# A change to a kernel

A Trainium2 kernel in Tile. Each change is traced through the code before it is run; then its result is given, and at the end why.

## The inputs

From the reference program:

~~~python
D_MODEL = 1024
BATCH = 1
SEQ = 512
DEPTH = 2
A_HEADS = 8
HEAD_DIM = 64
A_WIDTH = A_HEADS * HEAD_DIM
IDX_HEADS = 4
IDX_DIM = 64
TOPK_MAX = 256
Q_BLOCK = 128
ATTN_SCALE = HEAD_DIM ** -0.5
IDX_SCALE = (IDX_DIM ** -0.5) * (IDX_HEADS ** -0.5)
ROPE_THETA = 500000.0
ROT_DIM = HEAD_DIM // 4
B_HEADS = 4
B_DK = 32
B_DV = 64
B_KWIDTH = B_HEADS * B_DK
B_VWIDTH = B_HEADS * B_DV
GATE_RANK = 16
GATE_TAU = 16.0
CHUNK = 64
POOL_WINDOWS = (2, 4, 8, 16)
C_GROUPS = 4
C_GROUP_DIM = 64
C_WIDTH = C_GROUPS * C_GROUP_DIM
MIX_WIDTH = A_WIDTH + B_VWIDTH + C_WIDTH
SPLIT_SIZES = (
    A_WIDTH, A_WIDTH, A_WIDTH,
    IDX_HEADS * IDX_DIM, IDX_DIM, IDX_HEADS,
    B_KWIDTH, B_KWIDTH, B_VWIDTH, B_VWIDTH,
    GATE_RANK,
    C_WIDTH,
)
IN_WIDTH = sum(SPLIT_SIZES)
D_FF = 2816
CONV_WIDTH = 3
EPS = 1e-6
DEPTH_2 = 4
CTX_LEN = 256
GRID_W = 64
N_MIXERS = 3
N_SGU_LAYERS = (DEPTH_2 + 2) // 3
N_RWKV_LAYERS = (DEPTH_2 + 1) // 3
N_MLA_LAYERS = DEPTH_2 // 3
RMS_EPS = 1e-6
def setup_inputs(seed=0):
    out = dict(first_inputs(seed))
    for name, value in second_inputs(seed + 1).items():
        if name != "x":
            out[name + "_2"] = value
    return out
def setup_inputs(seed=0):
    import zlib
    import numpy as np
    out = dict(_drawn_inputs(seed))
    spreads = {}
    factors = {'b_gate': 8.0,
     'gla_norm_g': 5.362,
     'conv_b': 6.097,
     'ctx_2': 4.584,
     'c_ctx_2': 2.786,
     'sgu_gain_2': 8.0,
     'sgu_b_s_2': 8.0,
     'rwkv_w_lora1_2': 4.668,
     'rwkv_w_lora2_2': 4.92,
     'rwkv_a0_2': 8.0,
     'rwkv_k_k_2': 8.0,
     'rwkv_k_a_2': 8.0,
     'rwkv_ln_gain_2': 8.0,
     'rwkv_ln_bias_2': 8.0,
     'mla_q_norm_2': 8.0,
     'mla_kv_norm_2': 8.0,
     'mla_w_uq_2': 3.765,
     'mla_qk_gain_q_2': 8.0,
     'mla_qk_gain_k_2': 8.0}
    for name, (base, spread) in spreads.items():
        noise = np.random.default_rng([zlib.crc32(name.encode()), seed]).standard_normal(out[name].shape)
        drawn = base * np.exp(spread * noise) if base else spread * noise
        out[name] = __import__('jax').numpy.asarray(drawn.astype(out[name].dtype))
    for name, factor in factors.items():
        out[name] = (out[name] * factor).astype(out[name].dtype)
    return out
~~~

## The kernel

This version passes the check below. Parts that the changes do not touch are left out, as marked.

~~~python
# ... lines 1 to 5 stand in the diff
from concourse import mybir
from concourse.masks import make_identity
F32 = mybir.dt.float32
F32R = mybir.dt.float32r
I32 = mybir.dt.int32
U8 = mybir.dt.uint8
AF = mybir.ActivationFunctionType
ALU = mybir.AluOpType
AX = mybir.AxisListType
PSUM = bass.MemoryType.PSUM
D = 1024
KD = D // 128
S = 512
NCH = S // 128
C = 256
NEG = -1.0e30
class Net:
    def __init__(self, ctx, tc, ins):
        self.tc, self.nc, self.I = tc, tc.nc, ins
        nc = self.nc
        self.cp = ctx.enter_context(tc.tile_pool(name="cp", bufs=1))
# ... lines 27 to 29 left out
        self.ident = cp.tile([128, 128], F32, name="ident")
        make_identity(nc, self.ident)
# ... lines 32 to 43 left out
    def padded(self, pool, name, n):
        pads = [pool.tile([128, n + 8], F32, name=f"{name}{k}", bufs=1) for k in range(KD)]
# ... lines 46 to 49 left out
    def residual_tiles(self, pool, ctx_pool=None):
        if pool is not None:
            self.xpad, self.xT = self.padded(pool, "xT", S)
        if ctx_pool is not None:
            self.cpad, self.cT = self.padded(ctx_pool, "cT", C)
    @contextmanager
    def psum(self, na, nb, nw=0, nn=0):
        with ExitStack() as st:
            pool = lambda n, b: st.enter_context(self.tc.tile_pool(name=n, bufs=b, space=PSUM)) if b else None
            self.pa, self.pb, self.pw, self.pn = pool("pa", na), pool("pb", nb), pool("pw", nw), pool("pn", nn)
            yield
    def acc(self, shape=None):
        return self.pa.tile([128, 512], F32, tag="acc", name="acc")
    def wide(self):
        return self.pw.tile([128, 1024], F32, tag="wide", name="wide")
    def narrow(self):
        return self.pn.tile([128, 1024], F32, tag="narrow", name="narrow")
    def aux(self):
        return self.pb.tile([128, 512], F32, tag="aux", name="aux")
    def columns(self, name, parts, pool=None):
# ... lines 70 to 72 left out
        st = self.sp.tile([128, 128], F32, tag="colstage", name="colstage", bufs=1)
        at, where = 0, {}
        for key, cnt, ap in parts:
            nc.sync.dma_start(st[at:at + cnt, :], ap)
            where[key] = (at, cnt)
            at += cnt
        ps = self.aux()
        nc.tensor.transpose(ps[:, :n], st[:n, :], self.ident[:n, :n])
# ... lines 81 to 83 left out
    def wtile(self, srcs, kt, cols):
# ... lines 85 to 91 left out
        nc.scalar.copy(hi, raw)
# ... lines 93 to 105 left out
    def mm3(self, outs, w, h, first, last):
        mm = self.nc.tensor.matmul
        for n, (a, b) in enumerate(((w[0], h[0]), (w[0], h[1]), (w[1], h[0]))):
            for out, t0, t1 in outs:
                mm(out, lhsT=a, rhs=b[:, t0:t1], start=first and n == 0, stop=last and n == 2)
    def strip(self, outs, w, h, c0=0, m=128, first=True, last=True):
        for k, (hi, lo) in enumerate(w):
            self.mm3([(o[:m], t0, t1) for o, t0, t1 in outs], (hi[:, c0:c0 + m], lo[:, c0:c0 + m]), h[k],
                     first and k == 0, last and k == len(w) - 1)
# ... lines 115 to 118 left out
    def split(self, hi, lo, src, lo_eng=None):
        nc = self.nc
        nc.scalar.copy(hi, src)
        (lo_eng or nc.vector).tensor_tensor(lo, src, hi.bitcast(F32), ALU.subtract)
    def rsqrt(self, out, y, tmp_pool, w):
# ... lines 124 to 130 left out
        for _ in range(3):
# ... lines 132 to 135 left out
    def token_rs(self, tiles, width, pool, eps, nt, want_bc=True, tag=""):
# ... lines 137 to 139 left out
        for j, x in enumerate(tiles):
# ... lines 141 to 146 left out
        ps = self.aux()
# ... lines 148 to 157 left out
    def bcast_rows(self, rs, nt, pool, tag=""):
        nc = self.nc
        dg = pool.tile([128, nt, 128], F32, tag="t", name="rs_diag")
        nc.vector.tensor_tensor(dg, self.ident[:, None, :].to_broadcast([128, nt, 128]),
                                rs[:, :, None].to_broadcast([128, nt, 128]), ALU.mult)
        ps = self.aux()
# ... lines 164 to 167 left out
def load_tokens(net, src, nt, dst, pool):
    nc = net.nc
    st = []
    for c in range(nt):
        t = pool.tile([128, D], F32, tag=f"xst{c}", name="xst", bufs=1)
        nc.sync.dma_start(t, src[c * 128:(c + 1) * 128, :])
        st.append(t)
    for k in range(KD):
        ps = net.aux()
        for c in range(nt):
            nc.tensor.transpose(ps[:, c * 128:(c + 1) * 128], st[c][:, k * 128:(k + 1) * 128], net.ident)
        if k % 2:
            nc.scalar.copy(dst[k], ps[:, :nt * 128])
        else:
            nc.vector.tensor_copy(dst[k], ps[:, :nt * 128])
def store_tokens(net, src, nt, dst, pool):
    nc = net.nc
    for c in range(nt):
        o = pool.tile([128, D], F32, tag="ost", name="ost", bufs=2)
        for half in range(2):
            ps = net.aux()
            for j in range(4):
                k = half * 4 + j
                nc.tensor.transpose(ps[:, j * 128:(j + 1) * 128], src[k][:, c * 128:(c + 1) * 128], net.ident)
            if half:
                nc.scalar.copy(o[:, half * 512:half * 512 + 512], ps)
            else:
                nc.vector.tensor_copy(o[:, half * 512:half * 512 + 512], ps)
        nc.sync.dma_start(dst[c * 128:(c + 1) * 128, :], o)
# ... lines 197 to 200 left out
ROPE_THETA = 500000.0
# ... lines 202 to 211 left out
def rope_tables(net, cp):
    nc = net.nc
    inv = (np.float32(ROPE_THETA) ** (-(np.arange(0, 16, 2, dtype=np.float32)) / np.float32(16))).astype(np.float32)
# ... lines 215 to 219 left out
    for i in range(8):
        nc.vector.tensor_scalar(r[:, :, i:i + 1], pf[:, :, None], float(inv[i]), None, ALU.mult)
# ... lines 222 to 246 left out
class Block1:
    def __init__(self, net, cp):
        self.net, self.cp = net, cp
# ... lines 250 to 256 left out
        net, nc, cp = self.net, self.net.nc, self.cp
# ... lines 258 to 300 left out
        net, nc = self.net, self.net.nc
# ... lines 302 to 309 left out
    def layer(self, l, side=None):
        net, tc = self.net, self.net.tc
# ... lines 312 to 317 left out
    def attention(self, l, P, hp, ap):
        net, nc, I = self.net, self.net.nc, self.net.I
# ... lines 320 to 325 left out
        ps = net.acc()
# ... lines 327 to 329 left out
        ps = net.aux()
# ... lines 331 to 338 left out
        ps = net.aux()
# ... lines 340 to 366 left out
        def select():
            for i in range(1, NCH):
                L = (i + 1) * 128
                work = ap.tile([128, L], F32, name=f"work{i}", bufs=1)
                for h in range(IDX_H):
                    p0 = 64 * (h % 2)
# ... lines 373 to 422 left out
        def pooled_group():
            for j in range(2):
# ... lines 425 to 431 left out
                steps = ((1,), (1, 2)) if j == 0 else ((1, 2, 4), (1, 2, 4, 8))
# ... lines 433 to 449 left out
        def pooled_out():
            wpl = ap.tile([128, 2, 128], F32, name="wpl", bufs=1)
            nc.gpsimd.memset(wpl, 0.0)
            for g in range(4):
                p0 = 64 * (g % 2)
# ... lines 455 to 460 left out
                nc.vector.scalar_tensor_tensor(b, ps, P["ps"][:, j:j + 1], a.bitcast(F32), ALU.mult, ALU.subtract)
# ... lines 462 to 484 left out
    def softmax_attention(self, ap, qT, kT, v, bias, mix_tile):
        net, nc = self.net, self.net.nc
        units = [(pr, i, e) for pr in range(4) for i in range(NCH) for e in range(2)]
        def scores(pr, i, e):
            L = (i + 1) * 128
            p0 = 64 * e
# ... lines 491 to 502 left out
        def turned(s, sm, pr, i, e):
# ... lines 504 to 508 left out
            pt = net.acc()
# ... lines 510 to 515 left out
        def values(pT, pr, i, e):
            if (i, e) == (0, 0):
                po[pr] = net.aux()
            h = pr * 2 + e
            p0 = 64 * e
            for j in range(i + 1):
                nc.tensor.matmul(po[pr][p0:p0 + 64, i * 128:i * 128 + 128], lhsT=v[:, j, h * 64:h * 64 + 64],
                                 rhs=pT[:, j * 128:j * 128 + 128], start=(j == 0), stop=(j == i))
            if (i, e) == (NCH - 1, 1):
                a, b = mix_tile(pr)
                net.split(a, b, po[pr])
# ... lines 527 to 538 left out
    def gla(self, l, P, ap, tmp, idxT, qb, kb, vb, rb, mix_tile):
        net, nc, I = self.net, self.net.nc, self.net.I
# ... lines 541 to 544 left out
        ps = net.aux()
        nc.tensor.matmul(ps, lhsT=wg[64:80, :], rhs=idxT[64:80, :], start=True, stop=True)
# ... lines 547 to 557 left out
        A = [ap.tile([128, NCH, 128], F32, tag=f"gA{h}", name=f"gA{h}", bufs=1) for h in range(4)]
# ... lines 559 to 601 left out
        ps = net.aux()
# ... lines 603 to 606 left out
        st = None
        o = ap.tile([128, NCH, 256], F32, name="go", bufs=1)
        for c in range(NCH):
# ... lines 610 to 616 left out
            if c < NCH - 1:
                pu = net.aux()
                nc.tensor.matmul(pu[:, :256], lhsT=kdt[:, c * 128:c * 128 + 128], rhs=vb[:, c, :], start=True, stop=True)
                sn = ap.tile([128, 256], F32, tag="gst", name="gst", bufs=2)
# ... lines 621 to 646 left out
        net, nc, I = self.net, self.net.nc, self.net.I
# ... lines 648 to 683 left out
        for _ in side:
            pass
    def final_norm(self):
        net, nc = self.net, self.net.nc
        P = net.columns("fin", [("g", 8, net.I["final_norm_g"].rearrange("(r c) -> r c", c=128))])
        with net.tc.tile_pool(name="fin", bufs=3) as fp:
# ... lines 690 to 695 left out
class Block2:
    def __init__(self, net, cp, dram):
        self.net, self.cp, self.dram = net, cp, dram
# ... lines 699 to 718 left out
    def ada(self, i, pool):
        net, nc = self.net, self.net.nc
        W = net.I["ada_w_2"][i]
        m = self.mod[i] = self.cp.tile([128, 24, 2], F32, name=f"mod{i}")
        for g in range(6):
            ps = net.aux()
            for half in range(2):
                for q in range(2):
# ... lines 727 to 730 left out
                    for j in range(2):
                        p0 = 32 * (q * 2 + j)
# ... lines 733 to 745 left out
        net, nc = self.net, self.net.nc
# ... lines 747 to 768 left out
        for (ps, t0, t1), dst, j in zip(outs, (self.net.xT, self.net.cT), (0, 1)):
            nc.vector.scalar_tensor_tensor(dst[k], ps, m[:, 16 + k, j:j + 1], dst[k], ALU.mult, ALU.add)
    def sgu(self, i, j, with_ctx):
        net, nc, I = self.net, self.net.nc, self.net.I
# ... lines 773 to 854 left out
        net = self.net
# ... lines 856 to 869 left out
CH = 64
NS = (S + C) // CH
RK_EPS = 64e-5
DEC = -math.exp(-0.5)
def flip(ap, dim):
    a = [list(p) for p in ap.ap]
    st, n = a[dim]
    a[dim] = [-st, n]
    return bass.AP(tensor=ap.tensor, offset=ap.offset + st * (n - 1), ap=a)
def finish(gen):
    while True:
        try:
            next(gen)
        except StopIteration as e:
            return e.value
# ... lines 885 to 889 left out
def take(gen, n):
    for _ in range(n):
        if next(gen, gen) is gen:
            return
        yield
def weave(main, n, side):
    done = [0] * len(side)
    for i, _ in enumerate(main):
        for j, (g, m, *w) in enumerate(side):
            f0, f1 = w or (0.0, 1.0)
            while done[j] < m * min(1.0, ((i + 1) / n - f0) / (f1 - f0)):
                done[j] += 1
                next(g, None)
    for g, *_ in side:
        for _ in g:
            pass
class Rwkv:
    def __init__(self, b2, i):
        self.b2, self.net, self.i = b2, b2.net, i
        self.dp = b2.dram
# ... lines 910 to 914 left out
        self.ec = b2.cp.tile([128, KD, NS, 2], F32, name="rw_ec")
# ... lines 916 to 932 left out
    def head_scale(self, ap, sq, scale, eps, ps, wide):
        net, nc = self.net, self.net.nc
        n = NS // 2
        ps = ps()
# ... lines 937 to 946 left out
        nc.scalar.copy(rep, r[:, :, None].to_broadcast([128, 2 * n, 64]))
        yield
        w = wide()
        for c in range(n):
            o = w[c // 4][:, c % 4 * 128:c % 4 * 128 + 128] if isinstance(w, tuple) else w[:, c * 128:c * 128 + 128]
            nc.tensor.transpose(o, rep[:, 2 * c:2 * c + 2, :].rearrange("p e v -> p (e v)"), net.ident)
        yield
        return w if isinstance(w, tuple) else w[:, :2 * n * 64]
    def features(self):
        net, nc, I, i, tc = self.net, self.net.nc, self.net.I, self.i, self.net.tc
        b2, T = self.b2, S + C
        with tc.tile_pool(name="rwx", bufs=1) as xp:
            P = self.P = self.params(xp)
            m = b2.mod[i]
            xx = [xp.tile([128, T], F32, name=f"xx{k}") for k in range(KD)]
            for k in range(KD):
                nc.sync.dma_start(self.d["x"][k * 128:k * 128 + 128, :S], net.xT[k])
                nc.sync.dma_start(self.d["x"][k * 128:k * 128 + 128, S:], net.cT[k])
            hp = ((net.xT, net.xpad, S, 0), (net.cT, net.cpad, C, S))
            with tc.tile_pool(name="rwh", bufs=3) as ap:
                for j, (src, pad, n, t0) in enumerate(hp):
                    rs, bc = net.token_rs(src, D, ap, EPS, n // 128, tag=str(j))
                    for k in range(KD):
# ... lines 970 to 975 left out
            with tc.tile_pool(name="rwa", bufs=6) as ap:
# ... lines 977 to 987 left out
                nc.vector.memset(self.reset.rearrange("p (c t) -> p c t", t=CH)[:, :, 0:1], 0.0)
                w_in, l1, al1 = I["rwkv_w_in_2"][0], I["rwkv_w_lora1_2"][0], I["rwkv_a_lora1_2"][0]
                strips = 0
                for name, c in (("hw", 4), ("ha", 5), ("k", 1), ("r", 0), ("v", 2), ("z", 3)):
                    xs = []
                    for k in range(KD):
# ... lines 994 to 997 left out
                        for src, _, n, t0 in hp:
                            nc.vector.scalar_tensor_tensor(t[:, t0:t0 + n], xx[k][:, t0:t0 + n], mu, src[k], ALU.mult, ALU.add)
                        nc.scalar.copy(hi, t)
                        (nc.vector if c >= 4 and k % 2 else nc.gpsimd).tensor_tensor(lo, t, hi.bitcast(F32), ALU.subtract)
                        xs.append((hi, lo))
                    for f in range(1 if c >= 4 else KD):
                        if c >= 4:
                            src = (l1, al1)[c - 4]
                            hi, lo = net.wtile([(0, src[0]), (64, src[1])], KD, 128)
                            w = [(hi[:, k], lo[:, k]) for k in range(KD)]
# ... lines 1008 to 1018 left out
    def feature_out(self, name, f, ps):
        net, nc, ap = self.net, self.net.nc, self.ap
        rows = slice(f * 128, f * 128 + 128)
# ... lines 1022 to 1024 left out
        if name == "ha":
            nc.scalar.copy(self.ha, ps)
            return
        st = ap.tile([128, S + C], F32, tag="rst", name="rst", bufs=2)
# ... lines 1029 to 1031 left out
        else:
            nc.scalar.copy(st, ps)
        nc.sync.dma_start(self.d[name][rows, :], st)
        if name == "v":
            for d in range(2):
                src = st
                if d:
                    src = ap.tile([128, S + C], F32, tag="f", name="vflip")
                    nc.gpsimd.tensor_copy(src[:, :S], flip(st[:, :S], 1))
                    nc.gpsimd.tensor_copy(src[:, S:], flip(st[:, S:], 1))
                w = net.narrow()
                for c in range(NS // 2):
                    nc.tensor.transpose(w[:, c * 128:c * 128 + 128], src[:, c * 128:c * 128 + 128], net.ident)
                vt = ap.tile([128, NS // 2, 128], F32, tag="kq", name="vt", bufs=1)
                nc.scalar.copy(vt.rearrange("p c f -> p (c f)"), w[:, :S + C])
                for c0, n, r0 in ((0, 4, C), (4, 2, 0)):
                    nc.sync.dma_start(self.d["vt"][d, r0:r0 + n * 128, rows].rearrange("(c p) f -> p c f", p=128), vt[:, c0:c0 + n, :])
    def operands(self, f):
        net, nc, ap, P = self.net, self.net.nc, self.ap, self.P
        T = S + C
        rows = slice(f * 128, f * 128 + 128)
# ... lines 1053 to 1064 left out
        for dst, h, wl, b0 in ((th, self.hw, w2, 0), (ta, self.ha, a2, 16)):
            for t0, n in ((0, S), (S, C)):
# ... lines 1067 to 1069 left out
                for d in range(2):
                    nc.scalar.activation(dst[d][:, t0:t0 + n], ps[:, 512 * d:512 * d + n], AF.Tanh, scale=0.5, bias=col(self.hb, b0 + d * 8 + f))
        sq = tmp()
        nc.scalar.activation(sq, kt, AF.Square, scale=col(P["kk"], f))
        hs = finish(self.head_scale(ap, sq, 1.0, 1e-12, net.aux, net.narrow))
# ... lines 1075 to 1077 left out
        ch = lambda t: t.rearrange("p (s t) -> p s t", t=CH)
        for d in range(2):
            kd = ap.tile([128, T], F32, tag="kd", name="kd", bufs=2)
            kds.append(kd)
# ... lines 1082 to 1089 left out
            else:
                nc.vector.tensor_tensor_scan(flip(b, 1), self.reset, flip(ld, 1), 0.0, ALU.mult, ALU.add)
            nc.gpsimd.tensor_tensor(ld, b, ld, ALU.subtract)
            ar = ap.tile([128, NS, 2, CH], F32, tag="st_ar", name="st_ar", bufs=1)
            for t0, n, s0 in ((0, S, 4), (S, C, 0)):
                o = ar[:, s0:s0 + n // CH, 1]
                nc.scalar.activation(o if d == 0 else flip(flip(o, 1), 2), ch(b[:, t0:t0 + n]), AF.Exp)
            nc.vector.tensor_copy(self.ec[:, f, :, d], ar[:, :, 1, CH - 1])
            nc.scalar.activation(ld, ld, AF.Exp)
            nc.scalar.activation(b, b, AF.Exp, scale=-1.0)
            bk = ap.tile([128, NS, 2, CH], F32, tag="st_bk", name="st_bk", bufs=1)
            for t0, n, s0 in ((0, S, 4), (S, C, 0)):
                s1 = s0 + n // CH
                i_ = lambda t: ch(t[:, t0:t0 + n])
                o_ = lambda t: t if d == 0 else flip(flip(t, 1), 2)
                nc.vector.tensor_tensor(o_(ar[:, s0:s1, 0]), i_(ld), i_(kq), ALU.mult)
                nc.vector.tensor_tensor(o_(ar[:, s0:s1, 1]), o_(ar[:, s0:s1, 1]), i_(rt), ALU.mult)
                nc.vector.scalar_tensor_tensor(o_(bk[:, s0:s1, 0]), i_(ta[d]), 0.5, i_(b), ALU.mult, ALU.mult)
                nc.gpsimd.tensor_tensor(o_(bk[:, s0:s1, 1]), i_(kd), i_(b), ALU.mult)
            nc.sync.dma_start(self.d["ar"][d, rows, :], ar.rearrange("p s q t -> p (s q t)"))
            r0 = f * 128
            nc.sync.dma_start(self.d["bk"][d, r0:r0 + 64, :], bk[0:64].rearrange("p s q t -> p (s q t)"))
            dst = self.d["bk"][d, r0 + 64:r0 + 128, :].rearrange("p (s q t) -> p s q t", q=2, t=CH)
            for q in range(2):
                nc.sync.dma_start(dst[:, :, 1 - q, :], bk[64:128, :, q, :])
# ... lines 1115 to 1117 left out
    def bonus(self, f):
        net, nc, ap = self.net, self.net.nc, self.ap
        T = S + C
        rows = slice(f * 128, f * 128 + 128)
# ... lines 1122 to 1125 left out
        ps = net.narrow()
# ... lines 1127 to 1129 left out
        nc.sync.dma_start(self.d["bonus"][rows, :], v)
    def scan(self):
        net, nc, I, tc = self.net, self.net.nc, self.net.I, self.net.tc
        T = S + C
        for k in range(KD):
            nc.sync.dma_start(net.xT[k], self.d["x"][k * 128:k * 128 + 128, :S])
            nc.sync.dma_start(net.cT[k], self.d["x"][k * 128:k * 128 + 128, S:])
        with tc.tile_pool(name="rwk", bufs=1) as kp, tc.tile_pool(name="rwb", bufs=3) as ap, net.weight_pool(1, 1, 1):
            self.kp, self.ap = kp, ap
            P = self.P = self.params(kp)
            self.mask = kp.tile([128, 2, 64], F32, name="rmask")
            nc.gpsimd.memset(self.mask, 1.0)
            for e in range(2):
                for q, op in ((0, ALU.is_gt), (1, ALU.is_ge)):
                    v = self.mask[64 * e:64 * e + 64, q, :]
# ... lines 1145 to 1239 stand in the diff
        A = ap.tile([96, 32, 32], F32, tag="invA", name="invA", bufs=1)
        nc.sync.dma_start(A, cur["md"])
        Tm = ap.tile([96, 32, 32], F32, tag="invT", name="invT", bufs=1)
        eng = nc.gpsimd
        eng.memset(Tm, 0.0)
        eng.memset(bass.AP(tensor=Tm.tensor, offset=Tm.offset, ap=[list(Tm.ap[0]), [33, 32]]), 1.0)
        yield
        for j in range(31):
            n = 31 - j
            pr = ap.tile([96, 256], F32, tag="invP", name="invP", bufs=1)
            pv = pr[:, :n * (j + 1)].rearrange("p (i c) -> p i c", c=j + 1)
            eng.tensor_tensor(pv, A[:, j, j + 1:32][:, :, None].to_broadcast([96, n, j + 1]),
                              Tm[:, j, 0:j + 1][:, None, :].to_broadcast([96, n, j + 1]), ALU.mult)
            eng.tensor_tensor(Tm[:, j + 1:32, 0:j + 1], Tm[:, j + 1:32, 0:j + 1], pv, ALU.subtract)
            yield
# ... lines 1255 to 1261 stand in the diff
            nc.sync.dma_start(T1[64 * e:64 * e + 32], self.blocks(mt[1], e, 0))
            for h in range(2):
                q = 64 * e + 32 * h
                nc.sync.dma_start(TF[q:q + 32, :, 32 * h:32 * h + 32], self.blocks(mt[0], e, h))
            nc.gpsimd.memset(TF[64 * e + 32:64 * e + 64, :, 0:32], 0.0)
# ... lines 1267 to 1278 stand in the diff
            for e in range(2):
                bq = slice(64 * e + 32, 64 * e + 64)
                nc.scalar.copy(W[bq].rearrange("p a b -> p (a b)"), pw[bq, :256])
            yield
            pz = net.acc()
            for x in range(8):
                for e in range(2):
                    a, bq = slice(64 * e, 64 * e + 32), slice(64 * e + 32, 64 * e + 64)
                    nc.tensor.matmul(pz[a, x * 32:x * 32 + 32], lhsT=W[bq, x, :], rhs=TF[bq, g * 8 + x, 32:64],
                                     start=True, stop=True, tile_position=(64 * e + 32, 64 * e))
            yield
# ... lines 1290 to 1309 stand in the diff
        ps = cur["A", s] = self.net.aux()
        h = [slice(0, 64), slice(64, 128)]
        for d in range(2):
            for e in range(2):
                self.net.nc.tensor.matmul(ps[h[e], d * 64:d * 64 + 64], lhsT=G[h[1 - e], e, d, s % 4, 0, :], rhs=VU[h[1 - e], e, d, s % 4, :],
                                          start=d == 0, stop=s == 0, skip_group_check=True)
    def step(self, k, cur, s):
# ... lines 1317 to 1376 stand in the diff
        yield
        for p, t0, t1 in zip(ps, (0, S), (S, T)):
            nc.vector.tensor_tensor(y[:, t0:t1], y[:, t0:t1], p[:, :t1 - t0], ALU.subtract)
        yield
        sq = ap.tile([128, T], F32, tag="f", name="ysq")
        nc.scalar.activation(sq, y, AF.Square)
        yield
        hs = yield from self.head_scale(ap, sq, 1.0 / 64, RK_EPS, net.acc, lambda: (net.acc(), net.acc()))
        z, bonus = (ap.tile([128, T], F32, tag="f", name="ld_" + n) for n in "zb")
        nc.sync.dma_start(bonus, self.d["bonus"][rows, :])
        nc.sync.dma_start(z, self.d["z"][rows, :])
        for p, t0, t1 in zip(hs, (0, S), (S, T)):
            nc.vector.tensor_tensor(y[:, t0:t1], y[:, t0:t1], p[:, :t1 - t0], ALU.mult)
        yield
        nc.scalar.activation(y, y, AF.Identity, scale=col(P["lg"], k), bias=col(P["lb"], k))
        yield
        nc.gpsimd.tensor_tensor(y, y, bonus, ALU.add)
        yield
        nc.vector.scalar_tensor_tensor(y, y, 0.5, z, ALU.mult, ALU.mult)
        yield
        yh = ap.tile([128, T], F32R, tag="yh", name="yh", bufs=1)
        yl = ap.tile([128, T], F32R, tag="yl", name="yl", bufs=1)
        net.split(yh, yl, y, nc.gpsimd)
        yield
        for f in range(KD):
            if f % 4 == 0:
                hi, lo = net.wtile([(0, net.I["rwkv_w_out_2"][0][rows, f * 128:f * 128 + 512])], 1, 512)
            a, b = net.acc(), net.acc()
            outs = [(a, 0, S), (b[:, :C], S, T)]
            net.strip(outs, [(hi[:, 0], lo[:, 0])], [(yh, yl)], c0=f % 4 * 128)
            yield
            self.b2.residual(self.i, f, outs)
# ... lines 1409 to 1411 left out
NT2 = (S + C) // 128
def axial_tables():
    row = np.repeat(np.arange(S // 64, dtype=np.float32), 64)
    colp = np.tile(np.arange(64, dtype=np.float32), S // 64)
    inv = (np.float32(10000.0) ** (-np.arange(16, dtype=np.float32) / np.float32(16))).astype(np.float32)
    ang = np.concatenate([row[:, None] * inv, colp[:, None] * inv], axis=-1).astype(np.float32)
    f = lambda a: np.ascontiguousarray(np.tile(a.T.astype(np.float32), (4, 1)))
    return f(np.cos(ang)), f(np.sin(ang))
class Mla:
    def __init__(self, b2, i):
        self.b2, self.net, self.i = b2, b2.net, i
    def run(self):
        net, nc, I, tc = self.net, self.net.nc, self.net.I, self.net.tc
        i, T = self.i, S + C
# ... lines 1426 to 1428 left out
        with ExitStack() as es:
# ... lines 1430 to 1436 left out
            for j, n in enumerate(("mla_qk_gain_q_2", "mla_qk_gain_k_2")):
# ... lines 1438 to 1442 left out
            for b in range(4):
                src = b ^ 1
                nc.vector.tensor_scalar(perm[:, 32 * b:32 * b + 32], net.ident[:, 32 * src:32 * src + 32], -1.0 if b % 2 == 0 else 1.0, None, ALU.mult)
# ... lines 1446 to 1453 left out
            with net.psum(6, 2), tc.tile_pool(name="mla1", bufs=3) as ap:
                hT = self.b2.hidden(i, ap, ap, True)
                raw = [ap.tile([128, T], F32, name=f"ckr{k}", bufs=1) for k in range(2)]
                for k in range(2):
                    outs = self.b2.both(True)
                    net.strip(outs, net.wcols(w_in[:, 768 + k * 128:896 + k * 128], 128), hT)
                    for ps, t0, t1 in outs:
                        nc.scalar.copy(raw[k][:, t0:t1], ps[:, :t1 - t0])
# ... lines 1462 to 1468 left out
                ps = net.aux()
# ... lines 1470 to 1473 left out
                ps = net.aux()
                for c in range(NT2):
                    nc.tensor.transpose(ps[:, c * 64:c * 64 + 64], kr[:, c * 128:c * 128 + 128], net.ident[0:64, 0:64])
                nc.scalar.copy(krt.rearrange("p c d -> p (c d)"), ps[:, :NT2 * 64])
                self.normed(raw, ckv, cols["kvn"], 256, ((0, NCH), (NCH, 2)), ap)
                rawq = [ap.tile([128, S], F32, name=f"cqr{k}", bufs=1) for k in range(6)]
                for k in range(6):
                    ps = net.acc()
                    net.strip([(ps, 0, S)], net.wcols(w_in[:, k * 128:k * 128 + 128], 128), hT)
                    nc.scalar.copy(rawq[k], ps)
                for h in range(MH):
                    ps = net.acc()
# ... lines 1486 to 1494 left out
    def normed(self, raw, out, gain, width, parts, pool):
        net, nc = self.net, self.net.nc
        for c0, nt in parts:
            t0, t1 = c0 * 128, (c0 + nt) * 128
            rs, bc = net.token_rs([r[:, t0:t1] for r in raw], width, pool, EPS, nt, tag="m")
            for k, r in enumerate(raw):
                nc.vector.scalar_tensor_tensor(r[:, t0:t1], r[:, t0:t1], gain[:, k:k + 1], bc, ALU.mult, ALU.mult)
                net.split(out[k][0][:, t0:t1], out[k][1][:, t0:t1], r[:, t0:t1])
    def rotate(self, perm, src, dst, pool, p):
        net, nc = self.net, self.net.nc
        ps = net.aux()
# ... lines 1506 to 1508 left out
        nc.vector.tensor_tensor(dst, src, self.cos[:p], ALU.mult)
        nc.vector.tensor_tensor(dst, dst, t[:p], ALU.add)
    def heads(self, ap, cq, ckv, krt, kr2, zd, gr, gn, perm):
        net, nc, I, i = self.net, self.net.nc, self.net.I, self.i
        T = S + C
# ... lines 1514 to 1516 left out
        def project(p, os):
            for k2 in range(2):
                hi, lo = net.wtile([(0, w_out[p * 256:p * 256 + 256, k2 * 512:k2 * 512 + 512])], 2, 512)
                for k in range(4):
                    ps = net.acc()
                    net.strip([(ps, 0, S)], r3(hi, lo, 2), os, c0=k * 128)
                    self.b2.residual(i, k2 * 4 + k, [(ps, 0, S)])
        for p in range(MH // 2):
# ... lines 1525 to 1529 left out
            for c in range(NT2):
                ps = net.acc()
# ... lines 1532 to 1537 left out
                nc.scalar.copy(kn[:, c], p4[:, :, 0, :])
            nc.vector.tensor_tensor(k2, k2, kr2[:, :, None].to_broadcast([128, NT2, 2]), ALU.add)
# ... lines 1540 to 1546 left out
            nc.gpsimd.tensor_tensor(krs, krt[:, :, None, :].to_broadcast([128, NT2, 2, 64]), rk[:, :, :, None].to_broadcast([128, NT2, 2, 64]), ALU.mult)
            KT = []
            for e in range(3):
                kh = ap.tile([128, T], F32R, tag=f"KTh{e}", name=f"KTh{e}")
                kl = ap.tile([128, T], F32R, tag=f"KTl{e}", name=f"KTl{e}", bufs=1)
                for t0, t1 in ((0, S), (S, T)):
                    ps = net.aux()
                    for c in range(t0 // 128, t1 // 128):
                        src = kn[:, c, e] if e < 2 else krs[:, c].rearrange("p e d -> p (e d)")
                        nc.tensor.transpose(ps[:, c * 128 - t0:c * 128 - t0 + 128], src, net.ident)
                    net.split(kh[:, t0:t1], kl[:, t0:t1], ps[:, :t1 - t0])
                KT.append((kh, kl))
            qh, sqs = [], []
            for e in range(3):
# ... lines 1561 to 1565 left out
                ps = net.acc()
# ... lines 1567 to 1569 left out
                sqs.append(sq)
                a = ap.tile([128, S], F32R, tag=f"qh{e}", name="qh", bufs=1)
                b = ap.tile([128, S], F32R, tag=f"ql{e}", name="ql", bufs=1)
                qh.append((a, b))
# ... lines 1574 to 1585 left out
                qh.append((a, b))
            ps = net.aux()
            for c in range(NCH):
                ct = slice(c * 128, c * 128 + 128)
                nc.tensor.matmul(ps[:, c * 2:c * 2 + 2], lhsT=sqs[2][:, ct], rhs=self.halves, start=True, stop=False, skip_group_check=True)
                for e in range(2):
                    nc.tensor.matmul(ps[:, c * 2 + e:c * 2 + e + 1], lhsT=sqs[e][:, ct], rhs=net.ones[:, 0:1], start=False, stop=True, skip_group_check=True)
# ... lines 1593 to 1602 left out
            for e in range(2):
                h64 = slice(64 * e, 64 * e + 64)
                pt = net.acc()
# ... lines 1606 to 1658 left out
def network(tc, *args):
    I = dict(zip(_INS + _CONSTS, args))
    out = args[-1]
    with ExitStack() as ctx:
        net = Net(ctx, tc, I)
        dram = ctx.enter_context(tc.tile_pool(name="dram", bufs=1, space=bass.MemoryType.DRAM))
        cp = ctx.enter_context(tc.tile_pool(name="b2c", bufs=1))
        net.residual_tiles(ctx.enter_context(tc.tile_pool(name="res", bufs=1)))
        with net.psum(4, 4), net.weight_pool(), tc.tile_pool(name="b1c", bufs=1) as b1c:
# ... lines 1668 to 1674 left out
        net.residual_tiles(None, ctx.enter_context(tc.tile_pool(name="resc", bufs=1)))
        with net.psum(6, 2), tc.tile_pool(name="ldc", bufs=1) as lp:
            load_tokens(net, I["ctx_2"][0], 2, net.cT, lp)
        b2.run()
        with net.psum(6, 2), tc.tile_pool(name="st", bufs=1) as lp:
            store_tokens(net, net.xT, NCH, out[0], lp)
def kernel(**inputs):
# ... lines 1682 to 1687 left out
    for name in _INS + _CONSTS:
        a = np.ascontiguousarray(host[name])
        arrays["in_" + name] = a
        args.append(nc.dram_tensor("in_" + name, a.shape, mybir.dt.from_np(a.dtype), kind="ExternalInput").ap())
    args.append(nc.dram_tensor("out_x", (1, S, D), F32, kind="ExternalOutput").ap())
# ... lines 1693 to 1696 left out
~~~

## The check

Each version is built for the chip and then run in the instruction-level simulator with its race detector on. The run must end, and the outputs must be finite and agree with the reference within bounds. A version can fail by a data race, a semaphore race, a deadlock, NaN or inf, wrong values, a read of memory that it has not written, or a refusal by the build. The simulator fills memory that was never written with NaN and refuses most reads of bytes that still belong to an earlier tile. Tile gives a tile its slot at its first write; tiles of one tag take their slots in the order in which the code first writes them, while other ready work may be reordered; a deadlock over slots is found when the kernel is built.

## Change 1, to the kernel above

~~~diff
--- before.py
+++ after.py
@@ -1,5 +1,6 @@
 import math
 from contextlib import ExitStack, contextmanager
+from itertools import zip_longest
 import numpy as np
 import concourse.bass as bass
 import concourse.tile as tile
@@ -1145,95 +1146,124 @@
                     nc.gpsimd.affine_select(v, v, [[1, 64]], op, 0.0, base=0, channel_multiplier=-1)
             self.bones = self.head_blocks(kp, 1.0, "bones")
             self.bavg = self.head_blocks(kp, 1.0 / 64, "bavg")
-            self.groups = 0
+            self.slot = 0
             cur = [{} for k in range(KD)]
             finish(self.pairs(0, cur[0]))
-            weave(self.inverse(0, cur[0]), 47, [(self.pairs(1, cur[1]), 31)])
-            for _ in self.products(0, 0, cur[0]):
-                pass
-            out = None
-            for k in range(KD):
-                side = [(self.ahead(k, cur), 36)]
-                if out is not None:
-                    side += [(take(out, 12), 12, 0.0, 0.3), (out, 8, 0.3, 1.0)]
-                if k + 1 < KD:
-                    inv = self.inverse(k + 1, cur[k + 1])
-                    side += [(take(inv, 33), 33, 0.0, 0.5), (inv, 14, 0.7, 1.0)]
-                if k + 2 < KD:
-                    side.append((self.pairs(k + 2, cur[k + 2]), 31))
-                weave(self.steps(k, cur[k]), 6 * NS, side)
-                out = self.output(k, cur[k])
-            for _ in out:
-                pass
-    def ahead(self, k, cur):
-        for n in range(3 * k + 1, 3 * k + 4):
-            while self.groups < n - 1:
+            weave(self.inverse(0, cur[0]), 47, [(self.pairs(1, cur[1]), 16)])
+            ahead = self.ahead(cur)
+            for _ in range(6):
+                next(ahead)
+            for p in range(KD + 1):
+                side = [(take(ahead, 36), 36)]
+                if p > 1:
+                    out = self.output(p - 2, cur[p - 2])
+                    side += [(take(out, 12), 12, 0.0, 0.4), (out, 8, 0.4, 1.0)]
+                if p + 1 < KD:
+                    side += [(self.inverse(p + 1, cur[p + 1]), 47, 0.0, 0.95)]
+                if p + 2 < KD:
+                    side.append((self.pairs(p + 2, cur[p + 2]), 16))
+                weave(self.lanes(p, cur), 36, side)
+            finish(self.output(KD - 1, cur[KD - 1]))
+    def lanes(self, p, cur):
+        for s in range(6):
+            self.slot = 6 * p + s
+            steps = [self.step(k, cur[k], t) for k, t in ((p, s), (p - 1, s + 6)) if 0 <= k < KD]
+            for _ in zip_longest(*steps):
                 yield
-            if n // 3 < KD:
-                yield from self.products(n // 3, n % 3, cur[n // 3])
+    def ahead(self, cur):
+        for at, k, g in sorted((6 * k + 4 * g, k, g) for k in range(KD) for g in range(3)):
+            while self.slot < at - 2:
+                yield
+            yield from self.products(k, g, cur[k])
     def load_two(self, name, k, g, d, bufs):
         t = self.ap.tile([128, 4, 2, CH], F32, tag=name, name=name, bufs=bufs)
         self.net.nc.sync.dma_start(t.rearrange("p s q x -> p (s q x)"), self.d[name[:2]][d, k * 128:k * 128 + 128, g * 512:g * 512 + 512])
         return t
+    def load_both(self, name, k, g, bufs):
+        t = self.ap.tile([128, 2, 4, 2, CH], F32, tag=name, name=name, bufs=bufs)
+        self.net.nc.sync.dma_start(t.rearrange("p d s q x -> p d (s q x)"),
+                                   self.d[name[:2]][:, k * 128:k * 128 + 128, g * 512:g * 512 + 512].rearrange("d p x -> p d x"))
+        return t
     def products(self, k, g, cur):
         net, nc, ap = self.net, self.net.nc, self.ap
-        ar = [self.load_two("ar2", k, g, d, 4) for d in range(2)]
-        VU = ap.tile([128, 2, 2, 4, CH], F32, tag="VU", name="VU", bufs=2)
+        hf = [slice(0, 64), slice(64, 128)]
+        bk = self.load_both("bk2", k, g, 1)
+        ar = self.load_both("ar2", k, g, 3)
+        VU = ap.tile([128, 2, 2, 4, CH], F32, tag="VU", name="VU", bufs=3)
         for e in range(2):
             self.load_values(VU[64 * (1 - e):64 * (1 - e) + 64, e], k, e, g * C, 4)
-        TK = ap.tile([128, 2, 2, 4, CH], F32, tag="TK", name="TK", bufs=2)
-        cur["TK", g], cur["ar", g], cur["VU", g] = TK, ar, VU
-        bks = [self.load_two("bk2", k, g, d, 2) for d in range(2)]
-        yield
-        pt = [net.acc(), net.acc()]
-        for d, bk in enumerate(bks):
+        TK = ap.tile([128, 2, 2, 4, CH], F32, tag="TK", name="TK", bufs=3)
+        G = ap.tile([128, 2, 2, 4, 2, CH], F32, tag="G", name="G", bufs=3)
+        cur["TK", g], cur["ar", g], cur["VU", g], cur["G", g] = TK, ar, VU, G
+        yield
+        for d in range(2):
+            pk = net.acc()
             for s in range(4):
                 for e in range(2):
-                    h = slice(64 * e, 64 * e + 64)
+                    nc.tensor.matmul(pk[hf[1 - e], 128 * s:128 * s + 128], lhsT=bk[hf[e], d, s, 1 - e, :],
+                                     rhs=ar[hf[e], d, s].rearrange("p q x -> p (q x)"), start=True, stop=True)
+            for e in range(2):
+                h = hf[1 - e]
+                nc.vector.tensor_tensor(G[h, e, d], pk[h].rearrange("p (s q t) -> p s q t", q=2, t=CH),
+                                        self.mask[h, None].to_broadcast([64, 4, 2, CH]), ALU.mult)
+            yield
+        pb = net.acc()
+        for d in range(2):
+            for s in range(4):
+                for e in range(2):
                     c = 256 * d + 64 * s
-                    nc.tensor.transpose(pt[e][:, c:c + 64], bk[h, s].rearrange("p q x -> p (q x)"), net.ident[h, h])
-            yield
+                    nc.tensor.matmul(pb[hf[e], c:c + 64], lhsT=bk[hf[e], d, s, e, :], rhs=ar[hf[e], d, s, 1, :], start=True, stop=True)
         for e in range(2):
-            nc.scalar.copy(TK[:, e].rearrange("p d s t -> p (d s t)"), pt[e])
-        yield
+            h = hf[e]
+            nc.vector.tensor_tensor(G[h, e, :, :, 1].rearrange("p d s t -> p (d s) t"), pb[h].rearrange("p (x t) -> p x t", t=CH),
+                                    self.mask[h, None, 1].to_broadcast([64, 8, CH]), ALU.mult)
+        yield
+        for e in range(2):
+            pt = net.acc()
+            for d in range(2):
+                for s in range(4):
+                    c = 256 * d + 64 * s
+                    nc.tensor.transpose(pt[:, c:c + 64], bk[hf[e], d, s].rearrange("p q x -> p (q x)"), net.ident[hf[e], hf[e]])
+            nc.scalar.copy(TK[:, e].rearrange("p d s t -> p (d s t)"), pt)
+            yield
     def load_values(self, dst, k, e, r0, n):
         v = self.d["vt"]
         for d in range(2):
             src = v[d, r0:r0 + n * CH, k * 128 + 64 * e:k * 128 + 64 * e + 64].rearrange("(s p) v -> p s v", p=CH)
             self.net.nc.sync.dma_start(dst[:, d], src)
     @staticmethod
-    def blocks(t, e, h, g=None):
+    def blocks(t, e, h):
         p0 = (e * 2 + h) * 24
-        return (t[p0:p0 + 24] if g is None else t[p0 + 8 * g:p0 + 8 * g + 8]).rearrange("x j i -> j x i")
+        return t[p0:p0 + 24].rearrange("x j i -> j x i")
     def pairs(self, k, cur):
         net, nc, ap = self.net, self.net.nc, self.ap
         hf = [slice(0, 64), slice(64, 128)]
-        md = cur["md"] = self.dp.tile([96, 32, 32], F32, tag="rw_md", name="rw_md", bufs=3)
         gd = [(g, d) for g in range(3) for d in range(2)]
         load = lambda i: (self.load_two("bk1", k, *gd[i], 2), self.load_two("ar1", k, *gd[i], 2))
         nxt = load(0)
+        M = cur["M"] = ap.tile([128, 3, 2, 4, CH], F32, tag="M", name="M", bufs=2)
         yield
         for i, (g, d) in enumerate(gd):
             bk, ar = nxt
             if i < 5:
                 nxt = load(i + 1)
             if d == 0:
-                G = cur["G", g] = ap.tile([128, 2, 2, 4, 2, CH], F32, tag="G", name="G", bufs=7)
-            pg = [net.acc(), net.acc()]
+                pg = net.acc()
             for s in range(4):
-                for e, f in ((0, 0), (1, 1), (0, 1), (1, 0)):
-                    nc.tensor.matmul(pg[e][hf[f], 128 * s:128 * s + 128], lhsT=bk[hf[e], s, f, :],
-                                     rhs=ar[hf[e], s].rearrange("p q x -> p (q x)"), start=True, stop=True)
-                yield
-            for e in range(2):
-                nc.vector.tensor_tensor(G[:, e, d], pg[e].rearrange("p (s q t) -> p s q t", q=2, t=CH),
-                                        self.mask[:, None].to_broadcast([128, 4, 2, CH]), ALU.mult)
+                for e in range(2):
+                    c = 256 * d + 64 * s
+                    nc.tensor.matmul(pg[hf[e], c:c + 64], lhsT=bk[hf[e], s, e, :], rhs=ar[hf[e], s, 0, :], start=True, stop=True)
             yield
             if d:
-                for e in range(2):
-                    for h in range(2):
-                        q = 64 * e + 32 * h
-                        nc.sync.dma_start(self.blocks(md, e, h, g), G[q:q + 32, e].rearrange("p d s q t -> p (d s) q t")[:, :, 0, 32 * h:32 * h + 32])
+                nc.vector.tensor_tensor(M[:, g].rearrange("p d s t -> p (d s) t"), pg.rearrange("p (x t) -> p x t", t=CH),
+                                        self.mask[:, None, 0].to_broadcast([128, 8, CH]), ALU.mult)
+            yield
+        md = cur["md"] = self.dp.tile([96, 32, 32], F32, tag="rw_md", name="rw_md", bufs=3)
+        for e in range(2):
+            for h in range(2):
+                q = 64 * e + 32 * h
+                nc.sync.dma_start(self.blocks(md, e, h), M[q:q + 32].rearrange("p g d s t -> p (g d s) t")[:, :, 32 * h:32 * h + 32])
+        yield
     def inverse(self, k, cur):
         net, nc, ap = self.net, self.net.nc, self.ap
         mt = self.dp.tile([2, 96, 32, 32], F32, tag="rw_mt", name="rw_mt", bufs=2)
@@ -1255,7 +1285,7 @@
         nc.scalar.activation(A, Tm.rearrange("p i c -> p c i"), AF.Copy, scale=-1.0)
         nc.sync.dma_start(mt[0], A)
         nc.sync.dma_start(mt[1], Tm)
-        TA = cur["TT"] = ap.tile([128, 3, 2, 4, CH], F32, tag="TT", name="TT", bufs=2)
+        TA = cur["TT"] = ap.tile([128, 3, 2, 4, CH], F32, tag="TT", name="TT", bufs=3)
         T1 = ap.tile([128, 24, 32], F32, tag="T1", name="T1", bufs=1)
         TF = TA.rearrange("p g d s t -> p (g d s) t")
         for e in range(2):
@@ -1267,12 +1297,12 @@
         for _ in range(8):
             yield
         for g in range(3):
-            XF = cur["G", g].rearrange("p e d s q t -> p e (d s) q t")
+            M = cur["M"][:, g].rearrange("p d s t -> p (d s) t")
             pw = net.acc()
             for x in range(8):
                 for e in range(2):
                     a, bq = slice(64 * e, 64 * e + 32), slice(64 * e + 32, 64 * e + 64)
-                    nc.tensor.matmul(pw[bq, x * 32:x * 32 + 32], lhsT=XF[a, e, x, 0, 32:64], rhs=T1[a, g * 8 + x, :],
+                    nc.tensor.matmul(pw[bq, x * 32:x * 32 + 32], lhsT=M[a, x, 32:64], rhs=T1[a, g * 8 + x, :],
                                      start=True, stop=True, tile_position=(64 * e, 64 * e + 32))
             yield
             W = ap.tile([128, 8, 32], F32, tag="invW", name="invW", bufs=2)
@@ -1290,20 +1320,6 @@
             for e in range(2):
                 a = slice(64 * e, 64 * e + 32)
                 nc.scalar.activation(TF[a, g * 8:g * 8 + 8, 32:64], pz[a, :256].rearrange("p (x c) -> p x c", c=32), AF.Copy, scale=-1.0)
-            yield
-    def steps(self, k, cur):
-        cur["y"] = self.ap.tile([128, 2, S + C], F32, tag="yacc", name="yacc", bufs=2)
-        cur["st"] = None
-        self.values(cur, 0)
-        for s in range(NS):
-            yield from self.urgent(self.step(k, cur, s))
-            if s % 4 == 3:
-                self.groups += 1
-    def urgent(self, gen):
-        while True:
-            with self.net.tc.high_priority():
-                if next(gen, gen) is gen:
-                    return
             yield
     def values(self, cur, s):
         G, VU = cur["G", s // 4], cur["VU", s // 4]
@@ -1317,60 +1333,63 @@
         net, nc, ap = self.net, self.net.nc, self.ap
         g, q = s // 4, s % 4
         G, TK, ar, VU = (cur[n, g] for n in ("G", "TK", "ar", "VU"))
-        TT, st = cur["TT"], cur["st"]
         h = [slice(0, 64), slice(64, 128)]
         de = [(d, e) for d in range(2) for e in range(2)]
-        ps = cur["A", s]
-        py = net.aux()
+        if s == 0:
+            cur["y"] = ap.tile([128, S + C], F32, tag="yacc", name="yacc", bufs=3)
+            cur["st"] = None
+            self.values(cur, 0)
+        TT, st, ps = cur["TT"], cur["st"], cur.pop(("A", s))
+        mm = lambda o, d, e, a, b, last=True: nc.tensor.matmul(ps[h[e], o * 128 + d * 64:o * 128 + d * 64 + 64], lhsT=a, rhs=b,
+                                                               start=False, stop=last, skip_group_check=True)
+        part = lambda o: ps[:, o * 128:o * 128 + 128].rearrange("p (d v) -> p d v", v=64)
         if st is not None:
             for d, e in de:
-                nc.tensor.matmul(ps[h[e], d * 64:d * 64 + 64], lhsT=ar[d][h[e], q, 0, :], rhs=st[h[e], d, :], start=False, stop=True, skip_group_check=True)
-        yield
-        rh = ap.tile([128, 2, 64], F32, tag="rh", name="rh", bufs=2)
-        nc.vector.tensor_copy(rh, ps[:, :128].rearrange("p (d v) -> p d v", v=64))
-        if st is not None:
-            for d, e in de:
-                nc.tensor.matmul(py[h[e], d * 64:d * 64 + 64], lhsT=st[h[e], d, :], rhs=ar[d][h[e], q, 1, :], start=d == 0, stop=False, skip_group_check=True)
-        yield
-        ps = net.aux()
-        for d, e in de:
-            nc.tensor.matmul(ps[h[e], d * 64:d * 64 + 64], lhsT=TT[h[e], g, d, q, :], rhs=rh[h[e], d, :], start=True, stop=True)
-        yield
-        p3 = ps[:, :128].rearrange("p (d v) -> p d v", v=64)
-        nc.scalar.copy(VU[h[0], 0, :, q, :], p3[h[0]])
-        nc.vector.tensor_copy(VU[h[1], 1, :, q, :], p3[h[1]])
+                mm(0, d, e, ar[h[e], d, q, 0, :], st[h[e], d, :])
+        yield
+        rh = ap.tile([128, 2, 64], F32, tag="rh", name="rh", bufs=3)
+        nc.vector.tensor_copy(rh, part(0))
         if s < NS - 1:
             self.values(cur, s + 1)
         yield
+        for d, e in de:
+            mm(2, d, e, TT[h[e], g, d, q, :], rh[h[e], d, :])
+        yield
+        nc.scalar.copy(VU[h[0], 0, :, q, :], part(2)[h[0]])
+        nc.vector.tensor_copy(VU[h[1], 1, :, q, :], part(2)[h[1]])
+        yield
         if s < NS - 1:
-            pu = net.aux()
             for d, e in de:
-                nc.tensor.matmul(pu[h[e], d * 64:d * 64 + 64], lhsT=TK[:, e, d, q, :], rhs=VU[:, e, d, q, :], start=True, stop=True)
-        yield
-        if s < NS - 1:
-            sn = ap.tile([128, 2, 64], F32, tag="st", name="st", bufs=2)
-            u3 = pu[:, :128].rearrange("p (d v) -> p d v", v=64)
+                mm(3, d, e, TK[:, e, d, q, :], VU[:, e, d, q, :])
+            sn = ap.tile([128, 2, 64], F32, tag="st", name="st", bufs=6)
             ec = self.ec[:, k, s, :, None].to_broadcast([128, 2, 64])
             if st is not None:
-                nc.vector.tensor_tensor(sn, u3, st, ALU.add)
+                nc.vector.tensor_tensor(sn, part(3), st, ALU.add)
                 nc.vector.tensor_tensor(sn, sn, ec, ALU.mult)
             else:
-                nc.vector.tensor_tensor(sn, u3, ec, ALU.mult)
+                nc.vector.tensor_tensor(sn, part(3), ec, ALU.mult)
             cur["st"] = sn
+        yield
         for d, e in de:
-            nc.tensor.matmul(py[h[e], d * 64:d * 64 + 64], lhsT=VU[:, e, d, q, :], rhs=G[:, e, d, q, 1, :], start=st is None and d == 0, stop=True, skip_group_check=True)
+            if st is not None:
+                mm(1, d, e, st[h[e], d, :], ar[h[e], d, q, 1, :], False)
+            mm(1, d, e, VU[:, e, d, q, :], G[:, e, d, q, 1, :])
         for d in range(2):
             c = (8 + (s if d == 0 else 3 - s)) if s < 4 else (s - 4 if d == 0 else 11 - s)
-            dst = cur["y"][:, d, c * 64:c * 64 + 64]
-            nc.scalar.copy(flip(dst, 1) if d else dst, py[:, d * 64:d * 64 + 64])
+            dst = cur["y"][:, c * 64:c * 64 + 64]
+            if d:
+                dst = flip(dst, 1)
+            if s in (2, 3) or s >= 8:
+                nc.vector.tensor_tensor(dst, dst, part(1)[:, d], ALU.add)
+            else:
+                nc.scalar.copy(dst, part(1)[:, d])
         yield
     def output(self, k, cur):
         net, nc, ap, P = self.net, self.net.nc, self.ap, self.P
         T = S + C
         rows = slice(k * 128, k * 128 + 128)
         col = lambda t, j: t[:, j:j + 1]
-        nc.gpsimd.tensor_tensor(cur["y"][:, 0], cur["y"][:, 0], cur["y"][:, 1], ALU.add)
-        y = cur["y"][:, 0]
+        y = cur["y"]
         ps = [net.acc(), net.acc()]
         for p, t0, t1 in zip(ps, (0, S), (S, T)):
             nc.tensor.matmul(p[:, :t1 - t0], lhsT=self.bavg, rhs=y[:, t0:t1], start=True, stop=True)
~~~

### Trace

1. Hunks in order.
 - Import of `zip_longest`.
 - `scan` driver: `steps`/`groups` become `lanes`/`slot`; `ahead` becomes one generator.
 - `load_both`: new.
 - `products`: now builds G (3 bufs), with ar2 3, bk2 1, VU 3, TK 3; PSUM `pk`, `pb`, `pt`.
 - `blocks`, `pairs`: tag M (2 bufs), one `pg` per g, md filled in four DMAs.
 - `inverse`: TT 2→3, `pw` reads M.
 - `steps`, `urgent`: removed.
 - `step`: one aux bank in four 128-column parts; rh 3, st 6, yacc 3 with one plane.
 - `output`: reads `cur["y"]` directly.

2. Is every group ready in time? `lanes` yields 6 times per slot, and `weave(..., 36, ...)` with `(take(ahead, 36), 36)` gives one `next(ahead)` per yield. `products` yields 1+2+1+2 = 6 times. Sorted `at` values are 0, 4, 6, 8, 10, 12, 14 ..., starting at slot `at - 2`.
 - First: six nexts emit (0,0) whole.
 - (0,1): starts after phase 1 of slot 2 and is complete at that slot's end. Its first reader is `self.values(cur, 4)` in slot 3, phase 2.
 - Middle: (0,2), at=8, is emitted in slot 6 and read from slot 7 (k=0, t=7).
 - Last: (7,2), at=50, is emitted in slot 48 and read in slot 49.
 Starts are at least two slots apart, so none falls behind.

3. Could three bufs of G, VU, TK, ar2 block? Group n reuses the slot of n-3. In steady state that group has `at - 6` and its last step is slot `at - 3`, whereas emission starts in slot `at - 2`. The early case is looser: (0,2) reuses (0,0), used in slots 0–3. The releasing reads precede the new first writes in program order. bk2 with one buffer is freed by the `pt` transposes before the next load. No cycle.

4. Do M, TT, y and `cur` keys exist in time? `pairs(p + 2)` and `inverse(p + 1)` are drained by weave p. M(p+2) takes the slot of M(p), whose reader `inverse(p)` ended in weave p-1. TT(p+1) takes that of TT(p-2), last read in weave p-1. yacc: y(p), y(p-1) and y(p-2) live together, three bufs; `output(p - 2)` ends in weave p, and y(p+1) is first written after that. Outputs 0–6 run for p = 2..8 and 7 at the end.

5. Is G fully written where read? `pk` writes G[h[1-e], e, d] for both q; `pb` writes G[h[e], e, :, :, 1]. The unwritten part is G[h[e], e, :, :, 0]. `values` reads `G[h[1 - e], e, d, s % 4, 0, :]`, and the last product reads `G[:, e, d, q, 1, :]`. Neither touches it; the old reader in `inverse` now uses M. The M entry is bk[hf[e], s, e] against ar q=0 under mask q=0, which is the old G[hf[e], e, ..., 0]. md index g*8+d*4+s equals the old `8 * g` blocks. Closed.

6. Do the written-bits hold in the shared bank? `values` sets `start=d == 0` for e=0 and e=1, clearing the bank in quadrants 0–1 then 2–3. d=1 finds clear bits and overwrites. The Trainium skill's PSUM page says a matmul without `first_mm` overwrites where the bit is clear and adds where it is set. Thus part 0 accumulates; parts 2 and 3 are written once into clear columns; part 1 gets the st product, then adds VU·G. For s=0 only VU·G overwrites. No later start hits this tile: each `values` takes a new aux tile. `pk`, `pb`, `pt`, `pg` restart per column range and never accumulate.

7. Collisions across row tiles? In `values` the rows are h[1-e] and the output h[e]; `mm(0)` has rows h[e] into the same quadrants. For s≥1, `mm(0)` waits for `sn`, made from part 3 of the previous step; `values` normally sits before that step's mm(2) and mm(3). The pair of row tiles on `cur["A", s]` is also present before the change, so this adds no new pairing there, though a late `values` placement is not excluded by printed lines. mm(2) waits on `rh`, read by VectorE after `values` and mm(0). mm(3) and VU·G use all 128 rows, which overlap any 64-row tile. In `pk`, e=0 and e=1 write different quadrants; each `pt` has one row half only. Engine reads of the bank are ordered by Tile.

8. Is y right? d=0 visits chunks 8,9,10,11,0..7; d=1 visits 11,10,9,8,7..0. s=0,1 copy 8,11,9,10; s=2 adds to 10,9; s=3 adds to 11,8. s=4..7 copy 0,7,1,6,2,5,3,4; s=8..11 add 4,3,5,2,6,1,7,0. All 12 chunks are copied before being added. The add has one PSUM input; `flip(dst, 1)` was already in use.

9. Aux and acc slots. Two lanes keep at most four aux tiles: current and next each. A(s+1) needs only earlier tiles to finish, and none of their matmuls reads A(s+1). The `psum(...)` line for this phase is left out. Acc tiles held over yields: one `pg`, one `pw`/`pz`, two in `output`; each release needs SBUF data only. rh(n-3) and st(n-6) are read in earlier slots.

10. Space per partition for changed tags. Old: ar2 8192, TK 8192, VU 8192, G 57344, bk2 4096, TT 12288, yacc 12288, rh+st 2048 = 112640. New: 12288, 12288, 12288, 24576, 4096, M 12288, TT 18432, yacc 9216, rh 1536, st 3072 = 110080, which is 2560 less.

11. Shapes. `load_both` moves [128,2,512] on both sides. `mask[h, None, 1]` is [64,1,64], broadcast to [64,8,64]. (d s) merges in G, since 4·128 = 512. md DMA is [32,24,32] on both sides. No GpSimd operand touches PSUM.

12. Weighing. No fault was followed to a failure. The riskiest new access is the four-part aux bank with `start=False`; `start=d == 0` in `values` closes it by clearing both partition halves first. Remaining doubt lies in the unseen PSUM split and in row-tile ordering. The forecast is a pass.

Verdict before the run: it passes the check (chance of passing: 82 in 100).

### Result

The version passed the check.

## Why change 1 passed

A near version read memory that it had not written, or went out of bounds:

~~~text
RuntimeError: Attempt to read data for sbuf tensor G_21618 (id: 2943) accessed memory that's potentially conflicting with
  - xsl_20327 (line 997, 
~~~

From that version to this one:

~~~diff
--- before.py
+++ after.py
@@ -1152,5 +1152,6 @@
             weave(self.inverse(0, cur[0]), 47, [(self.pairs(1, cur[1]), 16)])
             ahead = self.ahead(cur)
-            next(ahead)
+            for _ in range(6):
+                next(ahead)
             for p in range(KD + 1):
                 side = [(take(ahead, 36), 36)]
@@ -1202,5 +1203,4 @@
                     nc.tensor.matmul(pk[hf[1 - e], 128 * s:128 * s + 128], lhsT=bk[hf[e], d, s, 1 - e, :],
                                      rhs=ar[hf[e], d, s].rearrange("p q x -> p (q x)"), start=True, stop=True)
-            yield
             for e in range(2):
                 h = hf[1 - e]
@@ -1214,5 +1214,4 @@
                     c = 256 * d + 64 * s
                     nc.tensor.matmul(pb[hf[e], c:c + 64], lhsT=bk[hf[e], d, s, e, :], rhs=ar[hf[e], d, s, 1, :], start=True, stop=True)
-        yield
         for e in range(2):
             h = hf[e]
@@ -1226,5 +1225,4 @@
                     c = 256 * d + 64 * s
                     nc.tensor.transpose(pt[:, c:c + 64], bk[hf[e], d, s].rearrange("p q x -> p (q x)"), net.ident[hf[e], hf[e]])
-            yield
             nc.scalar.copy(TK[:, e].rearrange("p d s t -> p (d s t)"), pt)
             yield
~~~

The weakest place is the start. `lanes` advances before its side work, so `step(0, ..., 0)` calls `values(cur, 0)` before any weave-driven `next(ahead)`. That reads `G[h[1 - e], e, d, s % 4, 0, :]` of group (0,0), which `products` must have written by then.

In the passing version `products` yields 1+2+1+2 = 6 times, and `for _ in range(6): next(ahead)` emits it whole, TK copies included, ahead of the loop.

The near version yielded 1+4+2+4 = 11 times and called `next(ahead)` once, which only reaches the yield after the loads. The first masked write of G came two nexts later. G's bytes still counted as `xsl`'s, hence "potentially conflicting with xsl". The message does not name the reading instruction; `values(cur, 0)` is likely.

Later groups were paced even there: a start every two slots gives 12 nexts for 11 yields, and (0,1)'s two `pk` masks precede `values(cur, 4)`. Six nexts with 11 yields would still leave the last TK copy after its first reader, so the removed yields matter too (not run).

The deciding rule, that most reads of a tile need an earlier write to it of the bytes read, comes from the check's text and the message.

On a chip. No chip run of this version is shown, and a pass in the simulator leaves that open.

The trace in hindsight. Step 2 decided it: "six nexts emit (0,0) whole", one next per lane yield, and each group complete a slot before its first reader. Step 5 added that every part of G that is read has been written. Recounted: 6 yields, starts 0, 4, 6, 8 ..., 46, 50, and 112640 against 110080 bytes agree. Step 9 rested on the left-out `psum` split; the pass settles that this sufficed in the build. The row-tile order doubted in step 7 is settled for the simulator only.

To carry over. When a producer generator is paced by yields beside its consumer, count the yields emitted before the consumer's first read, at start-up as well as in steady state, and note which of the two the weave advances first.
